# A change to a kernel

A Trainium2 kernel in raw Bass. Each change is traced through the code before it is run; then its result is given, and at the end why.

## The inputs

From the reference program:

~~~python
D_MODEL = 1024
BATCH = 1
SEQ = 512
DEPTH = 2
ATTN_HEAD_DIM = 64
ATTN_HEADS = D_MODEL // 128
ATTN_KV_HEADS = ATTN_HEADS // 4
ROPE_DIM = ATTN_HEAD_DIM // 4
ROPE_THETA = 500000.0
WINDOW = 128
ATTN_BLOCK = 128
MLSTM_HEAD_DIM = 128
MLSTM_HEADS = D_MODEL // 256
MLSTM_CHUNK = 64
CONV_WIDTH = 4
N_EXPERTS = 16
N_GROUPS = 4
EXPERTS_PER_GROUP = N_EXPERTS // N_GROUPS
TOP_K = 2
D_FF_EXPERT = D_MODEL // 2
MOE_BLOCK = 256
EPS = 1e-6
ATTN_Q_W = ATTN_HEADS * ATTN_HEAD_DIM
ATTN_KV_W = ATTN_KV_HEADS * ATTN_HEAD_DIM
MLSTM_W = MLSTM_HEADS * MLSTM_HEAD_DIM
IN_WIDTHS = (ATTN_Q_W, ATTN_KV_W, ATTN_KV_W, 2 * MLSTM_W, MLSTM_W, MLSTM_HEADS, MLSTM_HEADS, MLSTM_W, D_MODEL, D_MODEL)
D_IN = ATTN_Q_W + 2 * ATTN_KV_W + 4 * MLSTM_W + 2 * MLSTM_HEADS + 2 * D_MODEL
kernel_name = "hybrid_swa_mlstm_grouped_moe_trunk"
~~~

The reference program's inputs, by name, type and shape:

~~~text
x: float32 [1, 512, 1024]
c: float32 [1, 1024]
positions: int32 [1, 512]
ada_w: float32 [2, 1024, 6144]
ada_b: float32 [2, 6144]
norm_mix_w: float32 [2, 1024]
norm_ffn_w: float32 [2, 1024]
w_in: float32 [2, 1024, 4872]
b_igate: float32 [2, 4]
b_fgate: float32 [2, 4]
q_norm_w: float32 [2, 64]
k_norm_w: float32 [2, 64]
sinks: float32 [2, 8]
conv_w: float32 [2, 4, 1024]
conv_b: float32 [2, 1024]
mlstm_norm_w: float32 [2, 512]
w_attn_up: float32 [2, 512, 1024]
w_mlstm_up: float32 [2, 512, 1024]
w_out: float32 [2, 1024, 1024]
router_w: float32 [1024, 16]
router_bias: float32 [16]
w_gate: float32 [2, 16, 1024, 512]
w_up: float32 [2, 16, 1024, 512]
w_down: float32 [2, 16, 512, 1024]
~~~

## The kernel

This version passes the check below. Parts that the changes do not touch are left out, as marked.

~~~python
from contextlib import ExitStack
import numpy as np
import concourse.bass as bass
from concourse import mybir
ALU = mybir.AluOpType
ACT = mybir.ActivationFunctionType
F32 = mybir.dt.float32
BF16 = mybir.dt.bfloat16
I32 = mybir.dt.int32
U32 = mybir.dt.uint32
AX = mybir.AxisListType
P = 128
# ... lines 13 to 15 left out
MB = 64
# ... lines 17 to 50 left out
def trunk(nc, x, c, positions, ada_w, ada_b, norm_mix_w, norm_ffn_w, w_in, b_igate, b_fgate,
          q_norm_w, k_norm_w, sinks, conv_w, conv_b, mlstm_norm_w, w_attn_up, w_mlstm_up, w_out,
          router_w, router_bias, w_gate, w_up, w_down, out):
    _, S, D = x.shape
    DEPTH = ada_w.shape[0]
    NT = S // P
    KD = D // P
# ... lines 58 to 63 left out
    DM = 128
    E = router_w.shape[1]
# ... lines 66 to 70 left out
    MAXB = (2 * S + E * (MB - 1)) // MB
    ROWS = (MAXB * MB + P - 1) // P * P
# ... lines 73 to 76 left out
    yd = nc.dram_tensor("expert_results", [ROWS, D], F32).ap()
    xlin = nc.dram_tensor("token_rows", [S, D], F32).ap()
    xsave = nc.dram_tensor("x_kept", [S, D], F32).ap()
    with ExitStack() as ctx:
# ... lines 81 to 83 left out
        xs = sb("x_tokens", [P, NT, D])
        regA = sb("regA", [P, NT * D])
        hT = sb("h_features", [P, KD, S])
        regB = sb("regB", [P, 6 * S])
        regP = sb("regP", [P, 2 * 2 * 512])
        regU = sb("regU", [P, 2 * 516])
        vaug = sb("mlstm_v_and_one", [P, NT, HM, DM + 1])
        merged = sb("merged_features", [P, KD, S])
        xn = regA[:, :].rearrange("p (i d) -> p i d", i=NT)
# ... lines 93 to 96 left out
        qkT = regB[:, :].rearrange("p (c t) -> p c t", c=6)
        hmT = regB[:, 0:4 * S].rearrange("p (c t) -> p c t", c=4)
        num = regB[:, 4 * S:4 * S + HM * (DM + 1)].rearrange("p (h n) -> p h n", h=HM)
        pT = regP[:, :].rearrange("p (b k n) -> p b k n", b=2, k=2)
        ke = regP[:, 0:256].rearrange("p (b n) -> p b n", b=2)
        ex = regP[:, 256:512].rearrange("p (b n) -> p b n", b=2)
        wS = regP[:, 512:768].rearrange("p (b n) -> p b n", b=2)
        icb = regP[:, 768:768 + 2 * (DM + 1)].rearrange("p (b n) -> p b n", b=2)
        cst = regP[:, 1028:1028 + HM * (DM + 1)].rearrange("p (h n) -> p h n", h=HM)
        sqs = regP[:, 1544:1544 + 128]
        prm = regP[0:68, 1024:1024 + P]
        prm2 = regP[0:12, 1700:1700 + 2 * P]
        crow = regP[0:KD, 1024 + P:1024 + 2 * P]
        rt = regP[:, 0:1024]
# ... lines 111 to 114 left out
        conv_u = regU[:, :].rearrange("p (b n) -> p b n", b=2)
        tb = regU[:, 0:1024].rearrange("p (b n) -> p b n", b=2)
        gate_parts = regU[:, 519:519 + S]
        mflat = merged[:, :, :].rearrange("p a b -> p (a b)")
        small = mflat[:, 0:D]
        squares = hT[:, 0:2, :].rearrange("p a b -> p (a b)")
        head_squares = mflat[:, 1024:2048]
        xg = [mflat[0:MB, 0:D], mflat[MB:2 * MB, 0:D]]
        xT = mflat[:, 1024:1024 + KD * MB].rearrange("p (k r) -> p k r", k=KD)
        hsil = mflat[:, 1536:2048]
# ... lines 125 to 130 stand in the diff
        vflat = vaug[:, :, :, :].rearrange("p a b c -> p (a b c)")
        as8 = lambda ap: ap.rearrange("p (k n) -> p k n", k=KD)
        gate_w = [as8(ring[:, 1, :]), as8(ring[:, 3, :]), hT[:, :, :]]
        up_w = [as8(ring[:, 0, :]), as8(ring[:, 4, :]), as8(regA[:, :])]
        down_w = [[ring[:, 2, D * k:D * k + D] for k in range(FC)],
                  [regB[:, D * k:D * k + D] for k in range(FC - 1)] + [vflat[:, 0:D]],
                  [ring[:, 5, D * k:D * k + D] for k in range(FC)]]
        head_w = [as8(ring[:, 0, :]), as8(ring[:, 1, :]), as8(ring[:, 2, :]), hT[:, :, :]]
        ada_home = {"x": as8(xs[:, :, :].rearrange("p i d -> p (i d)")), "A": as8(regA[:, :]), 1: as8(ring[:, 1, :])}
        xtile = regP[:, 1024:2048].rearrange("p (k t) -> p k t", k=KD)
        rl_rows = regU[:, 0:P]
        rwa = regU[:, P:P + KD * 32].rearrange("p (k e) -> p k e", k=KD)
        idx = regU[0:MB, P:P + 32].bitcast(I32)
        idx_at = regU[0:MB, P + 32:P + 34].bitcast(I32)
        logit = regU[:, 448:512]
        lbias = regU[:, P + KD * 32:P + KD * 32 + E]
        mrow = regU[:, 0:1024].rearrange("p (b n) -> p b n", b=2)
        def sum_buf(n):
            buf = regU if n < N_HALVED else regP
            return buf[:, 512 * (n % 2):512 * (n % 2) + 512]
        ident = sb("ident", [P, P])
# ... lines 152 to 164 left out
        io64 = sb("iota64", [P, 64])
        pcol = sb("partition_number", [P, 1])
        nhalf = sb("minus_half", [P, 16])
        pc = sb("param_cols", [P, 96])
# ... lines 169 to 173 left out
        g1bc = sb("g1_rows", [P, D])
        g2bc = sb("g2_rows", [P, 512])
# ... lines 176 to 184 left out
        att = sb("att_small", [P, 2, 32])
# ... lines 186 to 190 left out
        in_block = regU[:, 512:768].bitcast(BF16).rearrange("p (j r) -> p j r", j=2 * NT)
        of_block = regU[:, 768:1024].bitcast(BF16).rearrange("p (j b) -> p j b", j=2 * NT)
        slot_u = sb("slot_index", [P, 2, NT], U32)
# ... lines 194 to 200 stand in the diff
        mix_sems, moe_sems = [], []
        def lsem(name):
# ... lines 203 to 205 left out
        def esem(name):
            s = ctx.enter_context(nc.semaphore(name))
            moe_sems.append(s)
            return s
# ... lines 210 to 218 left out
        head_sum, head_row, head_bc, head_read, param_cols, mod_ready = (gsem(n) for n in (
            "head_sum", "head_row", "head_bc", "head_read", "param_cols", "mod_ready"))
# ... lines 221 to 225 left out
        item_in = {n: lsem(f"{n}_in") for n in ("q", "kv", "mqk0", "mqk1", "mv", "mo", "ga0", "ga1", "ya", "yb",
                                                "gb0", "gb1", "wo0", "wo1")}
        x_kept = gsem("x_kept_out")
        ada_in = {at: lsem(f"ada_in_{at}") for at in ada_home}
        ada_summed, ada_total, ada_read = lsem("ada_summed"), lsem("ada_total"), lsem("ada_read")
        xg_in, y_out, idx_step = [gsem("xg_in0"), gsem("xg_in1")], esem("y_out"), esem("idx_step")
# ... lines 232 to 249 left out
        routed, tables, combined = lsem("routed"), lsem("tables"), esem("combined")
        xt_ready, xt_evac_a, xt_evac_d, gu_ready, sil_ready, hx_ready, ht_ready, ht_evac, y_ready, y_taken = (
# ... lines 252 to 257 stand in the diff
            return ap[bass.ds(l, 1)]
        def cols8(w, l, c0, n):
            return lay(w, l)[:, :, c0:c0 + n].rearrange("a (k p) n -> p (a k) n", p=P)
        SLOT = {"q": 3, "kv": 4, "mqk0": 5, "mqk1": 0, "mv": 1, "mo": 2, "ga0": 3, "ga1": 0, "ya": 1, "yb": 2,
                "gb0": 3, "gb1": 0, "wo0": 4, "wo1": 5}
        COLS = {"q": (AQ, 512), "kv": (AK, 256), "mqk0": (MQK, 512), "mqk1": (MQK + 512, 512), "mv": (MV, 512), "mo": (MO, 512),
# ... lines 264 to 266 left out
        def item(l, name):
# ... lines 268 to 270 left out
            if name in ("wo0", "wo1"):
                r = 512 * int(name[2])
                return slot(name, 4, D), lay(w_out, l)[:, r:r + 512, :].rearrange("a (k p) n -> p (a k) n", p=P)
            return slot(name, 4, D), cols8({"ya": w_attn_up, "yb": w_mlstm_up}[name], l, 0, D)
# ... lines 275 to 281 left out
        def blocks_through(eng, e):
            return eng.value_load(tabs[0:1, bass.ds(e + 32, 1)], min_val=1, max_val=MAXB)
# ... lines 284 to 293 left out
        def wait_reg(eng, sem, value):
            eng.wait_ge(sem, value)
            eng.sem_inc(passed, 1)
# ... lines 297 to 339 left out
        def _(sp):
# ... lines 341 to 359 left out
            with sp.Fori(0, DEPTH) as l:
# ... lines 361 to 366 left out
                sp.dma_start(g2bc[0:64, :], lay(ada_b, l)[:, 5 * D:5 * D + 512].to_broadcast([64, 512])).then_inc(g2_in, 16)
                sp.dma_start(g2bc[64:P, :], lay(ada_b, l)[:, 5 * D + 512:6 * D].to_broadcast([64, 512])).then_inc(g2_in, 16)
                sp.dma_start(xsave.rearrange("(i p) d -> p i d", p=P), xs[:, :, :]).then_inc(x_kept, 16)
# ... lines 370 to 374 left out
                with sp.If(l == 0):
                    sp.wait_ge(zeroed, 2)
                    sp.dma_start(yd.rearrange("(n p) d -> p n d", p=P),
                                 zeros.unsqueeze(1).to_broadcast([P, ROWS // P, D])).then_inc(rows_zeroed, 16)
# ... lines 379 to 404 left out
                def load_down(p, e):
                    if p != 1:
                        sp.dma_start(ring[:, (2, 1, 5)[p], :].rearrange("p (k n) -> p k n", k=FC), of(w_down, l, e)).then_inc(w_dn[p], 16)
                    else:
                        sp.dma_start(regB[:, :].rearrange("p (k n) -> p k n", n=D), of(w_down, l, e)[:, 0:FC - 1, :]).then_inc(w_dn[p], 16)
                        sp.dma_start(down_w[p][FC - 1].unsqueeze(1), of(w_down, l, e)[:, FC - 1:FC, :]).then_inc(w_dn[p], 16)
                def load_expert(p, e):
                    wait_reg(sp, gu_ready, blocks_through(sp, e - BUF))
                    load_gate(p, e)
                    load_up(p, e)
                    wait_reg(sp, y_ready, blocks_through(sp, e - BUF))
# ... lines 416 to 432 left out
                sp.dma_start(xs[:, :, :], xsave.rearrange("(i p) d -> p i d", p=P)).then_inc(x_back, 16)
# ... lines 434 to 445 left out
                sp.wait_ge(xt_ready, 1)
# ... lines 447 to 460 left out
                with sp.If(l < DEPTH - 1):
                    wait_reg(sp, gu_ready, blocks_through(sp, E - 3))
                    load(nxt, "q")
                    load(nxt, "kv")
                    wait_reg(sp, gu_ready, blocks_through(sp, E - 1))
                    wait_reg(sp, y_ready, blocks_through(sp, E - 1))
                with sp.If(l == DEPTH - 1):
                    for i in range(NT):
                        sp.wait_ge(combined, i + 1)
                        sp.dma_start(out[0, P * i:P * i + P, :], xs[:, i, :]).then_inc(out_done, 16)
            sp.wait_ge(out_done, 16 * NT)
        @block.gpsimd
        def _(pool):
            po = nc.gpsimd
# ... lines 475 to 480 left out
            po.memset(wgz[:, :, :], 0.0).then_inc(zeroed, 1)
            pool.wait_ge(zeroed, 1)
            po.memset(cz[:, :, :], 0.0)
            po.memset(zeros, 0.0).then_inc(zeroed, 1)
# ... lines 485 to 498 left out
            po.affine_select(out=triu[:, :], in_=onesb[:, :], compare_op=ALU.is_gt, fill=0.0, base=0,
                             pattern=[[1, P]], channel_multiplier=-1)
            for k in range(8):
                po.memset(thr[:, k:k + 1], float(MB * k) if k else -1.0)
            for g in range(4):
                po.memset(iog[:, g:g + 1], float(g - 8))
            po.iota(pcol[:, :], pattern=[[0, 1]], base=0, channel_multiplier=1, allow_small_or_imprecise_dtypes=True)
            pc_link(po.iota(io64[:, :], pattern=[[1, 64]], base=0, channel_multiplier=0, allow_small_or_imprecise_dtypes=True))
            def power(n, dst, src):
                pool.wait_ge(pow_ask, n)
                w = src.shape[1]
                po.tensor_tensor(dst, src, nhalf[:, 0:w], ALU.pow).then_inc(pow_done, 1)
            def head_power(t):
                for i in range(NT):
                    wait_head(pool, head_sq, t, NT, i + 1)
                    po.tensor_scalar(ss[:, i:i + 1], ss[:, i:i + 1], 1.0 / D, EPS, ALU.mult, ALU.add).then_inc(head_ask, 1)
                    wait_head(pool, head_ask, t, NT, i + 1)
                    po.tensor_tensor(rs[:, i:i + 1], ss[:, i:i + 1], nhalf[:, 0:1], ALU.pow).then_inc(head_pow, 1)
            head_power(0)
            pool.sem_inc(moe_done, 1)
            with pool.Fori(0, DEPTH) as l:
                start_layer(pool, l)
                pool.wait_ge(h1_ready, 2 * NT)
                po.memset(rstack[:, :], 0.0).then_inc(stack_zero, 1)
# ... lines 523 to 526 left out
                for j in range(KD):
                    pool.wait_ge(tb_sum, j + 1)
                    po.tensor_tensor(merged[:, j, :], merged[:, j, :], tb[:, j % 2, :], ALU.add).then_inc(merged_ready, 1)
                for i in range(NT):
                    power(9 + i, rs[:, 4 + i:5 + i], ss[:, 4 + i:5 + i])
                def gather_rows(p, index):
                    po.indirect_dma_start(out=xg[p], out_offset=None, in_=xlin,
                                          in_offset=bass.IndirectOffsetOnAxis(ap=index, axis=0)).then_inc(xg_in[p], 16)
                wait_reg(pool, moe_cleared, l + 1)
                wait_reg(pool, rows_out, l * (16 * NT) + 16 * NT)
                pool.wait_ge(idx_there, 1)
# ... lines 538 to 544 stand in the diff
                    wait_reg(pool, xt_ready, b + 1)
                    with pool.If(b % 2 == 0):
                        po.tensor_copy(idx_at[:, 0:1], idx[:, bass.ds(b + 2, 1)]).then_inc(idx_step, 1)
                        wait_reg(pool, idx_step, b + 1)
                        gather_rows(0, idx_at[:, 0:1])
                    with pool.Else():
# ... lines 551 to 559 stand in the diff
                    head_power(l + 1)
                pool.sem_inc(moe_done, 1)
        @block.scalar
        def _(act):
            ac = nc.scalar
            act.dma_start(xs[:, :, :], x.rearrange("a (i p) d -> p (a i) d", p=P)).then_inc(x_in, 16)
            act.wait_ge(c_cols, 1)
            ac.activation(cz[:, :, 0], ps[2][:, 0:KD], ACT.Silu).then_inc(act_const, 1)
            def square(t, i):
                ac.activation(head_squares, xs[:, i, :], ACT.Square, accum_out=ss[:, i:i + 1]).then_inc(head_sq, 1)
            def normalise(t, i):
                wait_head(act, head_pow, t, NT, i + 1)
                ac.activation(xn[:, i, :], xs[:, i, :], ACT.Copy, scale=rs[:, i:i + 1]).then_inc(head_xn, 1)
            def h1_evac(i):
                act.wait_ge(h1_ready, 2 * i + 1)
                for k in range(4):
                    ins = ac.activation(hT[:, k, P * i:P * i + P], h1_bank(i, 0)[:, P * k:P * k + P], ACT.Identity, scale=A1[:, k:k + 1],
                                        bias=modc[:, k:k + 1])
                ins.then_inc(h1_low, 1)
# ... lines 579 to 590 left out
            normalise(0, NT - 1)
            head_rows(0)
            act.sem_inc(moe_done, 1)
# ... lines 594 to 603 stand in the diff
                    ac.activation(qk_rows[:, i, 0:512], bank[:, :], ACT.Copy)
                    if i >= 1:
                        act.wait_ge(qk_sq, i)
                    ac.activation(small[:, 0:512], bank[:, :], ACT.Square).then_inc(free, 1)
                    if i == 0:
                        h1_evac(2)
                        h1_evac(3)
                    bank, free = ready(act, "kv", i)
# ... lines 612 to 645 left out
                def att_exp(u):
                    n, g = u // HKV, u % HKV
                    lo = 0 if n else P
# ... lines 649 to 734 left out
                for i in range(NT):
# ... lines 736 to 738 left out
                    ac.activation(squares, xs[:, i, :], ACT.Square, accum_out=ss[:, 4 + i:5 + i]).then_inc(ffn_sq, 1)
# ... lines 740 to 744 left out
                    act.dma_start(xlin[P * i:P * i + P, :], xn[:, i, :]).then_inc(rows_out, 16)
                act.wait_ge(z_there, 1)
                ac.activation(rt[:, 0:64], logit, ACT.Exp, scale=-1.0).then_inc(z_there, 1)
# ... lines 748 to 754 stand in the diff
                                             scale=A2[:, k:k + 1], bias=modc[:, 24 + k:25 + k])
                    last.then_inc(xt_evac_a, 1)
                def silu_():
                    ac.activation(hsil[64:P, :], ps[3][0:64, :], ACT.Silu).then_inc(sil_ready, 1)
                def h_evac():
                    ac.activation(hxT[:, :, :].rearrange("p k r -> p (k r)"), ps[4][:, 0:FC * MB], ACT.Copy).then_inc(ht_evac, 1)
                def store_rows(b):
                    wait_reg(act, y_taken, b + 2)
                    for h in range(2):
                        act.dma_start(yd[bass.ds(b * MB, MB), 512 * h:512 * h + 512], yb[64 * h:64 * h + 64, :]).then_inc(y_out, 16)
                act.wait_ge(xt_ready, 1)
                xt_act()
                act.wait_ge(gu_ready, 1)
                silu_()
                act.wait_ge(xt_ready, 2)
# ... lines 770 to 776 stand in the diff
                    xt_act()
# ... lines 778 to 784 stand in the diff
                    for i in range(NT):
                        act.wait_ge(combined, i + 1)
                        square(l + 1, i)
# ... lines 788 to 796 stand in the diff
            te = nc.tensor
            pe.wait_ge(c_in, 16)
            pe.wait_ge(pool_const, 2)
            te.transpose(ps[2][:, 0:KD], crow, ident[0:KD, 0:KD]).then_inc(c_cols, 1)
# ... lines 801 to 808 left out
                    ins = te.matmul(bank[:, q:q + 1], rows[:, P * q:P * q + P], ones[:, 0:1], start=True, stop=True)
                return ins
# ... lines 811 to 818 stand in the diff
                        pe.wait_ge(head_in[j], 16)
                        if j >= 2:
# ... lines 821 to 831 left out
            param_columns(0)
# ... lines 833 to 835 left out
            with pe.Fori(0, DEPTH) as l:
# ... lines 837 to 853 left out
                def h1_transposes(i):
                    wait_reg(pe, head_xn, l * NT + i + 1)
                    if i >= 2:
                        pe.wait_ge(h1_low, i - 1)
                        pe.wait_ge(h1_high, i - 1)
                    for k in range(KD):
                        ins = te.transpose(h1_bank(i, k // 4)[:, P * (k % 4):P * (k % 4) + P], xn[:, i, P * k:P * k + P], ident[:, :])
                        if k % 4 == 3:
                            ins.then_inc(h1_ready, 1)
                def token_group(name, i, w):
                    arrived(pe, name)
                    bank = take(name, i)
                    wv = slot(name, 8, w)
                    for k in range(KD):
                        ins = te.matmul(bank[:, 0:w], hT[:, k, P * i:P * i + P], wv[:, k, :], start=(k == 0), stop=(k == KD - 1))
                    ins.then_inc(pj_ready, 1)
                def feature_group(name, m, rhs, kn, w):
                    part = name if w == D else f"{name}{m // (w // P)}"
# ... lines 872 to 874 left out
                    c0 = P * (m % (w // P))
                    for k in range(kn):
# ... lines 877 to 891 stand in the diff
                    g = k % 4
                    ins = te.matmul(bank[32 * g:32 * g + 32, :], wgz[:, k, :], hT[:, k, :], start=(k < 4), stop=(k >= 4))
                ins.then_inc(pj_ready, 1)
                def qk_transposes(i):
                    pe.wait_ge(qk_ready, i + 1)
                    for name, c0, n in (("qT", 0, 4), ("kT", 4, 2)):
                        bank = take(name, i)
                        for m in range(n):
                            ins = te.transpose(bank[:, P * m:P * m + P], qk_rows[:, i, P * (c0 + m):P * (c0 + m) + P], ident[:, :])
# ... lines 901 to 921 left out
                def att_ptrans(u):
# ... lines 923 to 926 left out
                    for kb in range(0 if n else 1, 2):
                        for h in range(4):
                            ins = te.transpose(att_t[kb][:, P * h:P * h + P], prob[:, u % 2, h, P * kb:P * kb + P], ident[:, :])
# ... lines 930 to 963 left out
                for h in range(HM):
                    bank = take("mubc", h)
                    te.matmul(bank[:, :], ident[0:HM, h:h + 1].to_broadcast([HM, P]), rows4[:, 5, :], start=True, stop=True).then_inc(pj_ready, 1)
# ... lines 967 to 1085 left out
                nb = te.value_load(tabs[0:1, 47:48], min_val=E, max_val=MAXB)
                start_experts(pe, l)
                nb1 = te.value_load(tabs[0:1, 48:49], min_val=E - 1, max_val=MAXB - 1)
                rows_before = [te.value_load(tabs[0:1, 50 + p:51 + p], min_val=0, max_val=DEPTH * 16 * (MAXB // 2 + 1)) for p in range(2)]
                def x_transposes(p):
                    for k in range(KD):
                        ins = te.transpose(ps[(2, 6)[k % 2]][:, MB * k:MB * k + MB], xg[p][:, P * k:P * k + P],
                                           ident[MB * p:MB * p + MB, MB * p:MB * p + MB])
                    ins.then_inc(xt_ready, 1)
                def gate_up(p):
# ... lines 1096 to 1099 left out
                    ins.then_inc(gu_ready, 1)
                def h_transposes(b):
                    wait_reg(pe, hx_ready, b + 1)
                    for k in range(FC):
                        ins = te.transpose(ps[4][:, MB * k:MB * k + MB], hx[:, P * k:P * k + P], ident[0:MB, 0:MB])
                    ins.then_inc(ht_ready, 1)
                def down(p):
# ... lines 1107 to 1110 left out
                    ins.then_inc(y_ready, 1)
                def in_buffer(e, products, sems, each, held):
# ... lines 1113 to 1115 left out
                    with pe.If(e % BUF == 0):
                        there(0)
                    with pe.Else():
                        with pe.If(e % BUF == 1):
# ... lines 1120 to 1124 left out
                pe.wait_ge(xt_evac_a, 1)
                pe.wait_ge(xt_evac_d, 1)
                pe.wait_ge(w_gu[0], 32)
# ... lines 1128 to 1133 stand in the diff
                    e0 = te.value_load(tabs[0:1, bass.ds(b, 1)], min_val=0, max_val=E - 1)
                    pe.wait_ge(xt_evac_a, b + 2)
                    pe.wait_ge(xt_evac_d, b + 2)
                    in_buffer(e1, gate_up, w_gu, (32, 32, 32), (0, 0, 0))
                    with pe.If(b % 2 == 0):
# ... lines 1139 to 1141 left out
                        wait_reg(pe, xg_in[1], rows_before[1] + (b // 2) * 16 + 32)
                        x_transposes(1)
                    pe.wait_ge(ht_evac, b + 1)
# ... lines 1145 to 1157 stand in the diff
            ve = nc.vector
            cstep = [0]
            def clink(ins):
# ... lines 1161 to 1164 left out
            clink(ve.tensor_tensor(fold[:, :], ident[:, 0:E], ident[:, 32:32 + E], ALU.add))
            clink(ve.tensor_tensor(fold[:, :], fold[:, :], ident[:, 64:64 + E], ALU.add))
            clink(ve.tensor_tensor(fold[:, :], fold[:, :], ident[:, 96:96 + E], ALU.add))
# ... lines 1168 to 1176 left out
            def hlink(ins):
                hn[0] += 1
                ins.then_inc(head_step, 1)
                dve.wait_ge(head_step, hn[0])
# ... lines 1181 to 1188 stand in the diff
                ve.sem_inc(mod_ready, 1)
            head_cols(0)
            ve.sem_inc(head_read, 1)
            for j in range(HEAD_ADA):
                dve.wait_ge(head_bc, j + 1)
                hlink(ve.tensor_copy(modc[:, 4 * j:4 * j + 4], ps[2 + j % 2][:, 0:4]))
# ... lines 1195 to 1197 left out
            def h1_evac(i):
                dve.wait_ge(h1_ready, 2 * i + 2)
                for k in range(4, KD):
                    ins = ve.tensor_scalar(hT[:, k, P * i:P * i + P], h1_bank(i, 1)[:, P * (k - 4):P * (k - 4) + P], A1[:, k:k + 1], modc[:, k:k + 1],
                                           ALU.mult, ALU.add)
# ... lines 1203 to 1209 stand in the diff
            for f in range(HALF):
                ins = ve.tensor_scalar(rt[:, 64:96].rearrange("p (i f) -> p i f", f=HALF)[:, :, f], rt[:, 4:8], float(inv[f]), None, ALU.mult)
            hlink(ins)
            parts, rest = [], 2.0 * np.pi
            for bits in (8, 8, 8):
                e = np.floor(np.log2(rest)) - (bits - 1)
                parts.append(float(np.floor(rest / 2.0 ** e) * 2.0 ** e))
                rest -= parts[-1]
            parts.append(float(rest))
            BIG = 12582912.0
            hlink(ve.tensor_copy(rt[:, 96:128], rt[:, 64:96]))
            for off, shift, last in ((64, 0.0, 0.0), (96, 0.25, float(np.pi / 2))):
                a, k = rt[:, off:off + 32], rt[:, 128:160]
                hlink(ve.tensor_scalar(k, a, float(1.0 / (2.0 * np.pi)), shift, ALU.mult, ALU.add))
                hlink(ve.tensor_scalar(k, k, BIG, None, ALU.add))
                hlink(ve.tensor_scalar(k, k, -BIG, None, ALU.add))
                for part in parts:
                    hlink(ve.scalar_tensor_tensor(a, k, -part, a, ALU.mult, ALU.add))
# ... lines 1228 to 1233 stand in the diff
                asks = [0]
                def link(ins):
                    n[0] += 1
                    ins.then_inc(dve_step, 1)
                    dve.wait_ge(dve_step, n[0])
# ... lines 1239 to 1242 left out
                def mod_chunk(n):
# ... lines 1244 to 1251 left out
                    elif j in (10, 11):
                        r = 64 * (j - 10)
                        wait_reg(dve, g2_in, l * 32 + 32)
                        link(ve.tensor_tensor(g2bc[r:r + 64, :], bank[r:r + 64, :], g2bc[r:r + 64, :], ALU.add))
# ... lines 1256 to 1258 left out
                    if not ahead and j == 9:
                        link(ve.tensor_tensor(modc[:, 24:40], modc[:, 24:40], pc[:, 80:96], ALU.add))
                        link(ve.scalar_tensor_tensor(A2[:, :], modc[:, 32:40], 1.0, pc[:, 72:80], ALU.add, ALU.mult))
# ... lines 1262 to 1320 left out
                def att_max(u):
                    nb_, g = u // HKV, u % HKV
                    lo = 0 if nb_ else P
# ... lines 1324 to 1335 left out
                def att_norm(u):
                    nb_ = u // HKV
                    lo = 0 if nb_ else P
# ... lines 1339 to 1415 left out
                def m_state(u):
# ... lines 1417 to 1424 left out
                    kv = ps[6 + u % 2][:, 0:DM + 1]
# ... lines 1426 to 1433 left out
                def m_finish(c_):
# ... lines 1435 to 1448 left out
                    ve.tensor_tensor(mo, mo, fin[:, 8:12].unsqueeze(2).to_broadcast([P, HM, DM]), ALU.mult).then_inc(hm_ready, 1)
# ... lines 1450 to 1466 left out
                for i in range(NT):
                    bank, free = ready(dve, "hmT", i)
                    ve.tensor_tensor(hmT[:, :, P * i:P * i + P], bank[:, :].rearrange("p (h t) -> p h t", h=HM),
                                     wmc[:, :].unsqueeze(2).to_broadcast([P, HM, P]), ALU.mult).then_inc(free, 1)
# ... lines 1471 to 1492 left out
                for i in range(NT):
                    for h in range(2):
# ... lines 1495 to 1497 left out
                        ve.tensor_tensor(xs[:, i, 512 * h:512 * h + 512], xs[:, i, 512 * h:512 * h + 512], regP[:, 0:512], ALU.add).then_inc(x_upd, 1)
# ... lines 1499 to 1567 left out
                cmp, nbk, cum, base, cnt = r(532, 128), r(660, 16), r(676, 16), r(692, 16), r(708, 64)
                by_token = lambda a: a.rearrange("p (i e) -> p i e", e=E)
                link(ve.tensor_tensor(cmp.rearrange("p (e k) -> p e k", k=8), bank[:, 64:80].unsqueeze(2).to_broadcast([P, E, 8]),
                                      thr[:, :].unsqueeze(1).to_broadcast([P, E, 8]), ALU.is_gt))
                link(ve.tensor_reduce(nbk, cmp.rearrange("p (e k) -> p e k", k=8), AX.X, ALU.add))
                link(ve.tensor_tensor_scan(cum, ones[:, 0:E], nbk, 0.0, ALU.mult, ALU.add))
                link(ve.tensor_tensor(base, cum, nbk, ALU.subtract))
                link(ve.scalar_tensor_tensor(by_token(cnt), base.unsqueeze(1).to_broadcast([P, NT, E]), float(MB), by_token(bank[:, 0:64]),
                                             ALU.mult, ALU.add))
                lo, hi = r(776, 4), r(772, 4)
                link(ve.scalar_tensor_tensor(ms, cnt, 1.0, one, ALU.add, ALU.mult))
                ve.tensor_reduce(hi, by_token(ms), AX.X, ALU.max)
                link(ve.tensor_reduce(lo, by_token(ms), AX.X, ALU.add))
                link(ve.tensor_tensor(lo, lo, hi, ALU.subtract))
                block, row = r(780, 2 * NT), r(788, 2 * NT)
                link(ve.tensor_scalar(block, r(772, 2 * NT), 1.0 / MB, 0.5 / MB - 0.5 - 1.0 / MB, ALU.mult, ALU.add))
                link(ve.tensor_scalar(block, block, BIG, None, ALU.add))
                link(ve.tensor_scalar(block, block, -BIG, None, ALU.add))
                link(ve.scalar_tensor_tensor(row, block, -float(MB), r(772, 2 * NT), ALU.mult, ALU.add))
                ve.scalar_tensor_tensor(in_block, io64[:, :].unsqueeze(1).to_broadcast([P, 2 * NT, 64]), 1.0,
                                        row.unsqueeze(2).to_broadcast([P, 2 * NT, 64]), ALU.add, ALU.is_equal)
                at_block, at_tile = of_block[:, :, 0:32], of_block[:, :, 32:64]
                link(ve.tensor_tensor(at_block, io64[:, 0:32].unsqueeze(1).to_broadcast([P, 2 * NT, 32]),
                                      block.unsqueeze(2).to_broadcast([P, 2 * NT, 32]), ALU.is_equal))
                link(ve.tensor_tensor(at_tile.rearrange("p (k i) b -> p k i b", k=2), at_block.rearrange("p (k i) b -> p k i b", k=2),
                                      io64[:, 0:NT].unsqueeze(1).unsqueeze(3).to_broadcast([P, 2, NT, 32]), ALU.mult))
# ... lines 1594 to 1596 left out
                link(ve.tensor_copy(r(800, 32)[0:MB], ps[7][0:MB, P:P + 32]))
                link(ve.scalar_tensor_tensor(idx[:, :], ps[7][0:MB, P + 32:P + 64], float(P), r(800, 32)[0:MB], ALU.mult, ALU.add))
                ve.sem_inc(idx_there, 1)
                tb32, first = regP[0:1, 1152:1664], regP[0:1, 1664:1696]
                link(ve.tensor_tensor(tb32.rearrange("p (b e) -> p b e", e=E), cum[0:1, :].unsqueeze(1).to_broadcast([1, 32, E]),
                                      io64[0:1, 0:32].unsqueeze(2).to_broadcast([1, 32, E]), ALU.is_le))
# ... lines 1603 to 1608 stand in the diff
                ve.sem_inc(tables, 1)
                half = rows_seen[:, 2:3]
                link(ve.tensor_scalar(half, cum[0:1, E - 1:E], 0.5, -0.25, ALU.mult, ALU.add))
# ... lines 1612 to 1614 left out
                link(ve.tensor_scalar(rows_seen[:, 3:4], cum[0:1, E - 1:E], 16.0, 16.0, ALU.mult, ALU.add))
                link(ve.tensor_tensor(rows_seen[:, 3:4], rows_seen[:, 3:4], half, ALU.subtract))
                for k, at in ((1, hi), (0, lo)):
                    ins = ve.tensor_scalar(slot_u[:, k, :], at, 1.0, None, ALU.subtract)
                link(ins)
                for k, at in enumerate((lo, hi)):
                    link(ve.tensor_tensor(by_token(big), by_token(ms), at.unsqueeze(2).to_broadcast([P, NT, E]), ALU.is_equal))
                    link(ve.tensor_tensor(big, big, s_, ALU.mult))
                    link(ve.tensor_reduce(wsel[:, k, :], by_token(big), AX.X, ALU.add))
                link(ve.tensor_tensor(red, wsel[:, 0, :], wsel[:, 1, :], ALU.add))
                link(ve.reciprocal(red, red))
                link(ve.tensor_tensor(wsel[:, :, :], wsel[:, :, :], red.unsqueeze(1).to_broadcast([P, 2, NT]), ALU.mult))
# ... lines 1627 to 1681 stand in the diff
_INS = ["x", "c", "positions", "ada_w", "ada_b", "norm_mix_w", "norm_ffn_w", "w_in", "b_igate", "b_fgate",
        "q_norm_w", "k_norm_w", "sinks", "conv_w", "conv_b", "mlstm_norm_w", "w_attn_up", "w_mlstm_up",
        "w_out", "router_w", "router_bias", "w_gate", "w_up", "w_down"]
# ... lines 1685 to 1697 left out
~~~

## The check

Each version is built for the chip and then run in the instruction-level simulator with its race detector on. The run must end, and the outputs must be finite and agree with the reference within bounds. A version can fail by a data race, a semaphore race, a deadlock, NaN or inf, wrong values, a read of memory that it has not written, or a refusal by the build. The simulator fills memory that was never written with NaN and refuses most reads of bytes that still belong to an earlier tile. The race detector takes semaphore waits and drains, with what follows from them, as order. Queue order serves between TensorE's matmuls and transposes, except in the row-tile case below; on another engine it does not order a compute instruction's write after an earlier compute instruction's read, whatever the distance. It also counts as data races, when nothing orders them, two engines on one PSUM bank and 32-partition quadrant, reads included; two matmuls from different row tiles of one tiling mode into one bank and quadrant; and two Pool instructions in which different Q7 cores both read or both write the same 16 partitions, the cores being counted from each operand's start partition. A wait on an engine's compute instruction covers its earlier compute instructions. Most reads of SBUF or PSUM bytes last written under another tensor's name are refused, padding included.

## Change 1, to the kernel above

~~~diff
--- before.py
+++ after.py
@@ -125,6 +125,10 @@
         hx = mflat[0:MB, 2048:2560]
         hxT = mflat[:, 2560:2560 + FC * MB].rearrange("p (k r) -> p k r", k=FC)
         yb = mflat[:, 3072:3584]
+        kept = [mflat[:, 3584:4096], yb]
+        picks = regU[:, 512:1024].rearrange("p (i a r) -> p i a r", i=NT, a=2)
+        pick_part = [regP[:, 512 * k:512 * k + 512].rearrange("p (i a r) -> p i a r", i=NT, a=2) for k in range(2)]
+        pickT = [regP[:, 512 * a:512 * a + 512] for a in range(2)]
         rows4 = mflat[0:HM, D:D + 6 * S].rearrange("p (r t) -> p r t", r=6)
         zeros = vaug[:, :, :, :].rearrange("p a b c -> p (a b c)")[:, 0:D]
         yg = [hT[:, :, :].rearrange("p a b -> p (a b)").rearrange("p (i d) -> p i d", i=NT), xn]
@@ -194,7 +198,11 @@
         wsel = sb("gate_weights", [P, 2, NT])
         tabs = sb("block_tables", [1, 64], I32)
         rows_seen = tabs[0:1, 56:60].bitcast(F32)
+        kept_at = att[:, 0, 0:16].rearrange("p (a k i) -> p a k i", a=2, k=2)
+        kept_from = att[:, 0, 16:17]
+        wfar = att[:, 1, 0:8].rearrange("p (k i) -> p k i", k=2)
         ps = [ctx.enter_context(nc.psum_tensor(f"bank{b}", [P, 512], F32)) for b in range(8)]
+        kept_bank = [ps[0:2], ps[2:4], ps[6:8], ps[0:2]]
         pj = ps[0:2]
         att_s = [ps[2], ps[3]]
         att_t = [ps[4], ps[5]]
@@ -252,6 +260,8 @@
             esem(n) for n in ("xt_ready", "xt_evac_a", "xt_evac_d", "gu_ready", "sil_ready", "hx_ready",
                               "ht_ready", "ht_evac", "y_ready", "y_taken"))
         w_gu = [esem(f"w_gate_up{p}") for p in range(BUF)]
+        picks_built, picks_turned, picks_taken, kept_ready, kept_read = (esem(n) for n in (
+            "picks_built", "picks_turned", "picks_taken", "kept_ready", "kept_read"))
         DN = (16, 32, 16)
         out_done, passed = gsem("out_done"), gsem("passed")
         def lay(ap, l):
@@ -538,7 +548,6 @@
                 gather_rows(0, idx[:, 0:1])
                 gather_rows(1, idx[:, 1:2])
                 pool.wait_ge(tables, 1)
-                nb = po.value_load(tabs[0:1, 47:48], min_val=E, max_val=MAXB)
                 nb1 = po.value_load(tabs[0:1, 48:49], min_val=E - 1, max_val=MAXB - 1)
                 start_experts(pool, l)
                 with pool.Fori(0, nb1) as b:
@@ -551,9 +560,10 @@
                         po.tensor_copy(idx_at[:, 1:2], idx[:, bass.ds(b + 2, 1)]).then_inc(idx_step, 1)
                         wait_reg(pool, idx_step, b + 1)
                         gather_rows(1, idx_at[:, 1:2])
-                for k in range(2):
-                    wait_reg(pool, y_out, (nb if k else blocks_through(po, E - 2)) * 32 + 32)
-                    for i in range(NT):
+                nb2 = po.value_load(tabs[0:1, 49:50], min_val=E - 2, max_val=MAXB - 2)
+                wait_reg(pool, y_out, nb2 * 32 + 32)
+                for i in range(NT):
+                    for k in range(2):
                         po.indirect_dma_start(out=yg[k][:, i, :], out_offset=None, in_=yd,
                                               in_offset=bass.IndirectOffsetOnAxis(ap=slot_u[:, k, i:i + 1], axis=0)).then_inc(yg_in[k][i], 16)
                 with pool.If(l < DEPTH - 1):
@@ -594,10 +604,10 @@
             start_layer(act, 0)
             act.wait_ge(mod_ready, 1)
             h1_evac(0)
-            h1_evac(1)
             act.wait_ge(angles, 1)
             ac.activation(sinr[:, :, :].rearrange("p i f -> p (i f)"), rt[:, 64:96], ACT.Sin).then_inc(act_const, 1)
             ac.activation(cosr[:, :, :].rearrange("p i f -> p (i f)"), rt[:, 96:128], ACT.Sin).then_inc(act_const, 1)
+            h1_evac(1)
             with act.Fori(0, DEPTH) as l:
                 for i in range(NT):
                     bank, free = ready(act, "q", i)
@@ -748,7 +758,7 @@
                 act.wait_ge(tables, 1)
                 nb = ac.value_load(tabs[0:1, 47:48], min_val=E, max_val=MAXB)
                 start_experts(act, l)
-                nb1 = ac.value_load(tabs[0:1, 48:49], min_val=E - 1, max_val=MAXB - 1)
+                nb2 = ac.value_load(tabs[0:1, 49:50], min_val=E - 2, max_val=MAXB - 2)
                 def xt_act():
                     for k in range(0, KD, 2):
                         last = ac.activation(xT[:, k, :], ps[2][:, MB * k:MB * k + MB], ACT.Identity,
@@ -770,7 +780,7 @@
                 xt_act()
                 act.wait_ge(ht_ready, 1)
                 h_evac()
-                with act.Fori(0, nb1) as b:
+                with act.Fori(0, nb2) as b:
                     act.wait_ge(gu_ready, b + 2)
                     silu_()
                     act.wait_ge(xt_ready, b + 3)
@@ -778,7 +788,12 @@
                     act.wait_ge(ht_ready, b + 2)
                     h_evac()
                     store_rows(b)
-                store_rows(nb1)
+                act.wait_ge(gu_ready, nb)
+                silu_()
+                act.wait_ge(xt_ready, nb + 1)
+                xt_act()
+                act.wait_ge(ht_ready, nb)
+                h_evac()
                 with act.If(l < DEPTH - 1):
                     start_layer(act, l + 1)
                     wait_reg(act, mod_ready, l + 2)
@@ -788,9 +803,10 @@
                         wait_head(act, head_sq, l + 1, NT, i + 1)
                         if i:
                             normalise(l + 1, i - 1)
-                        if i >= 2:
-                            h1_evac(i - 2)
+                        if i == 2:
+                            h1_evac(0)
                     normalise(l + 1, NT - 1)
+                    h1_evac(1)
                 act.sem_inc(moe_done, 1)
         @block.tensor
         def _(pe):
@@ -811,8 +827,8 @@
             def param_columns(t):
                 wait_head(pe, params_in, t, 7 * 16, 7 * 16)
                 for r in range(2):
-                    te.transpose(ps[2][:, P + 16 * r:P + 16 * r + 12], prm2.rearrange("t (p r) -> t r p", r=2)[:, r, :], ident[0:12, 0:12])
-                te.transpose(ps[2][:, 0:68], prm, ident[0:68, 0:68]).then_inc(param_cols, 1)
+                    te.transpose(ps[7][:, P + 16 * r:P + 16 * r + 12], prm2.rearrange("t (p r) -> t r p", r=2)[:, r, :], ident[0:12, 0:12])
+                te.transpose(ps[7][:, 0:68], prm, ident[0:68, 0:68]).then_inc(param_cols, 1)
             def head_mods():
                 for j in range(HEAD_ADA + 1):
                     if j < HEAD_ADA:
@@ -877,15 +893,16 @@
                         ins = te.matmul(bank[:, :], wv[:, k, c0:c0 + P], rhs[:, k, :], start=(k == 0), stop=(k == kn - 1))
                     ins.then_inc(pj_ready, 1)
                 h1_transposes(0)
-                h1_transposes(1)
                 for i in range(NT):
                     pe.wait_ge(h1_low, i + 1)
                     pe.wait_ge(h1_high, i + 1)
                     token_group("q", i, 512)
                     if i == 0:
+                        h1_transposes(1)
                         h1_transposes(2)
+                    token_group("kv", i, 256)
+                    if i == 0:
                         h1_transposes(3)
-                    token_group("kv", i, 256)
                 bank = take("gates")
                 wait_reg(pe, spreads_in, l * 8 * 16 + 8 * 16)
                 for k in range(KD):
@@ -1128,6 +1145,11 @@
                 gate_up(0)
                 wait_reg(pe, xg_in[1], rows_before[1] + 16)
                 x_transposes(1)
+                pe.wait_ge(picks_built, 1)
+                for a in range(2):
+                    for i in range(NT):
+                        ins = te.transpose(ps[a][:, P * i:P * i + P], picks[:, i, a, :].unsqueeze(1).to_broadcast([P, 2, MB]), ident[:, :])
+                ins.then_inc(picks_turned, 1)
                 h_transposes(0)
                 with pe.Fori(0, nb1) as b:
                     e1 = te.value_load(tabs[0:1, bass.ds(b + 1, 1)], min_val=0, max_val=E - 1)
@@ -1145,13 +1167,30 @@
                     pe.wait_ge(y_taken, b + 1)
                     in_buffer(e0, down, w_dn, DN, HELD)
                     h_transposes(b + 1)
+                with pe.If(l < DEPTH - 1):
+                    param_columns(l + 1)
                 pe.wait_ge(ht_evac, nb)
                 pe.wait_ge(y_taken, nb)
                 last = (E - 1) % BUF
                 wait_reg(pe, w_dn[last], (l + 1) * (HELD[last] * DN[last]))
                 down(last)
-                with pe.If(l < DEPTH - 1):
-                    param_columns(l + 1)
+                def kept_rows(i, a):
+                    for h in range(2):
+                        ins = te.matmul(kept_bank[i][h][:, :], pickT[a][64 * h:64 * h + 64, P * i:P * i + P], kept[a][64 * h:64 * h + 64, :],
+                                        start=(a == 0), stop=(a == 1))
+                    if a == 1:
+                        ins.then_inc(kept_ready, 1)
+                pe.wait_ge(picks_taken, 1)
+                kept_rows(0, 0)
+                kept_rows(1, 0)
+                pe.wait_ge(y_taken, nb + 1)
+                kept_rows(0, 1)
+                kept_rows(1, 1)
+                for i in (2, 3):
+                    if i == 3:
+                        pe.wait_ge(kept_read, 1)
+                    kept_rows(i, 0)
+                    kept_rows(i, 1)
                 pe.sem_inc(moe_done, 1)
         @block.vector
         def _(dve):
@@ -1181,8 +1220,8 @@
             def head_cols(t):
                 wait_head(dve, param_cols, t, 1, 1)
                 ve.tensor_copy(pc[:, 72:96].rearrange("p (m r) -> p m r", r=2),
-                               ps[2][:, P:P + 32].rearrange("p (r m) -> p m r", r=2)[:, 0:12, :])
-                hlink(ve.tensor_copy(pc[:, 0:68], ps[2][:, 0:68]))
+                               ps[7][:, P:P + 32].rearrange("p (r m) -> p m r", r=2)[:, 0:12, :])
+                hlink(ve.tensor_copy(pc[:, 0:68], ps[7][:, 0:68]))
             def head_mod(raw):
                 hlink(ve.tensor_tensor(modc[:, 0:16], raw, pc[:, 52:68], ALU.add))
                 hlink(ve.scalar_tensor_tensor(A1[:, :], modc[:, 8:16], 1.0, pc[:, 0:8], ALU.add, ALU.mult))
@@ -1203,7 +1242,6 @@
                 ins.then_inc(h1_high, 1)
             start_layer(dve, 0)
             h1_evac(0)
-            h1_evac(1)
             dve.wait_ge(pos_in, 16)
             hlink(ve.tensor_copy(rt[:, 4:8], rt[:, 0:4].bitcast(I32)))
             inv = np.power(np.float32(THETA), -(np.arange(0, ROPE, 2, dtype=np.float32) / np.float32(ROPE)), dtype=np.float32)
@@ -1228,6 +1266,7 @@
                 hlink(ve.tensor_scalar(a, a, last, None, ALU.add))
                 hlink(ve.tensor_scalar(a, a, 3.1415925, -3.1415925, ALU.min, ALU.max))
             ve.sem_inc(angles, 1)
+            h1_evac(1)
             dve.wait_ge(act_const, 3)
             with dve.Fori(0, DEPTH) as l:
                 n = [0]
@@ -1603,6 +1642,7 @@
                 link(ve.tensor_reduce(first, tb32.rearrange("p (b e) -> p b e", e=E), AX.X, ALU.add))
                 ve.tensor_copy(tabs[0:1, 0:32], first)
                 ve.tensor_copy(tabs[0:1, 32:48], cum[0:1, :])
+                ve.tensor_scalar(tabs[0:1, 49:50], cum[0:1, E - 1:E], 2.0, None, ALU.subtract)
                 link(ve.tensor_scalar(tabs[0:1, 48:49], cum[0:1, E - 1:E], 1.0, None, ALU.subtract))
                 link(ve.tensor_tensor(rows_seen[:, 0:2], rows_seen[:, 0:2], rows_seen[:, 2:4], ALU.add))
                 link(ve.tensor_copy(tabs[0:1, 50:52], rows_seen[:, 0:2]))
@@ -1627,55 +1667,112 @@
                 start_experts(dve, l)
                 nb = ve.value_load(tabs[0:1, 47:48], min_val=E, max_val=MAXB)
                 nb1 = ve.value_load(tabs[0:1, 48:49], min_val=E - 1, max_val=MAXB - 1)
+                nb2 = ve.value_load(tabs[0:1, 49:50], min_val=E - 2, max_val=MAXB - 2)
                 def xt_dve():
                     for k in range(1, KD, 2):
                         last = ve.tensor_scalar(xT[:, k, :], ps[6][:, MB * k:MB * k + MB], A2[:, k:k + 1], modc[:, 24 + k:25 + k], ALU.mult, ALU.add)
                     last.then_inc(xt_evac_d, 1)
-                def y_row():
-                    ve.tensor_tensor(yb, ps[5][:, :], g2bc[:, :], ALU.mult).then_inc(y_taken, 1)
+                def y_row(to):
+                    ve.tensor_tensor(to, ps[5][:, :], g2bc[:, :], ALU.mult).then_inc(y_taken, 1)
+                def h_row():
+                    ve.tensor_tensor(hx, ps[3][64:P, :], hsil[64:P, :], ALU.mult).then_inc(hx_ready, 1)
+                def build_picks():
+                    link(ve.tensor_scalar(kept_from, cum[:, E - 1:E], float(MB), -2.0 * MB, ALU.mult, ALU.add))
+                    for k, at in enumerate((lo, hi)):
+                        for a in range(2):
+                            ve.tensor_scalar(kept_at[:, a, k, :], at, kept_from, 1.0 + MB * a, ALU.subtract, ALU.subtract)
+                        ins = ve.scalar_tensor_tensor(wfar[:, k, :], at, kept_from, wsel[:, k, :], ALU.is_le, ALU.mult)
+                    link(ins)
+                    for k in range(2):
+                        for i in range(NT):
+                            for a in range(2):
+                                ins = ve.tensor_scalar(pick_part[k][:, i, a, :], io64[:, :], kept_at[:, a, k, i:i + 1], wsel[:, k, i:i + 1],
+                                                       ALU.is_equal, ALU.mult)
+                    link(ins)
+                    ve.tensor_tensor(picks[:, :, :, :], pick_part[0], pick_part[1], ALU.add).then_inc(picks_built, 1)
                 ve.sem_inc(y_taken, 1)
                 ve.sem_inc(y_out, 32)
                 dve.wait_ge(xt_ready, 1)
                 xt_dve()
+                build_picks()
                 dve.wait_ge(sil_ready, 1)
-                ve.tensor_tensor(hx, ps[3][64:P, :], hsil[64:P, :], ALU.mult).then_inc(hx_ready, 1)
+                h_row()
                 dve.wait_ge(xt_ready, 2)
                 xt_dve()
-                with dve.Fori(0, nb1) as b:
+                dve.wait_ge(picks_turned, 1)
+                for a in range(2):
+                    ins = ve.tensor_copy(pickT[a], ps[a][:, :])
+                ins.then_inc(picks_taken, 1)
+                with dve.Fori(0, nb2) as b:
                     dve.wait_ge(sil_ready, b + 2)
                     dve.wait_ge(ht_ready, b + 1)
-                    ve.tensor_tensor(hx, ps[3][64:P, :], hsil[64:P, :], ALU.mult).then_inc(hx_ready, 1)
+                    h_row()
                     dve.wait_ge(xt_ready, b + 3)
                     xt_dve()
                     dve.wait_ge(y_ready, b + 1)
                     dve.wait_ge(y_out, b * 32 + 32)
-                    y_row()
-                dve.wait_ge(y_ready, nb)
-                dve.wait_ge(y_out, nb * 32)
-                y_row()
-                def combine(k, i):
+                    y_row(yb)
+                dve.wait_ge(sil_ready, nb)
+                dve.wait_ge(ht_ready, nb1)
+                h_row()
+                dve.wait_ge(xt_ready, nb + 1)
+                xt_dve()
+                dve.wait_ge(y_ready, nb1)
+                y_row(kept[0])
+                def far(k, i):
                     dve.wait_ge(yg_in[k][i], l * 16 + 16)
-                    hlink(ve.scalar_tensor_tensor(xs[:, i, :], yg[k][:, i, :], wsel[:, k, i:i + 1], xs[:, i, :], ALU.mult, ALU.add))
+                    hlink(ve.scalar_tensor_tensor(xs[:, i, :], yg[k][:, i, :], wfar[:, k, i:i + 1], xs[:, i, :], ALU.mult, ALU.add))
+                def near(i):
+                    dve.wait_ge(kept_ready, i + 1)
+                    for h in range(2):
+                        ins = ve.tensor_tensor(xs[:, i, 512 * h:512 * h + 512], xs[:, i, 512 * h:512 * h + 512], kept_bank[i][h][:, :], ALU.add)
+                    hlink(ins)
+                    ve.sem_inc(kept_read, 1)
+                def last_row():
+                    dve.wait_ge(y_ready, nb)
+                    dve.wait_ge(y_out, nb2 * 32 + 32)
+                    y_row(kept[1])
+                def whole():
+                    ve.sem_inc(combined, 1)
                 ve.sem_clear(head_step)
                 with dve.If(l < DEPTH - 1):
                     hn[0] = 0
                     head_cols(l + 1)
                     head_mod(modn[:, :])
-                    for i in range(NT):
-                        combine(0, i)
-                    for i in range(NT):
-                        combine(1, i)
-                        ve.sem_inc(combined, 1)
+                    far(0, 0)
+                    far(1, 0)
+                    last_row()
+                    far(0, 1)
+                    near(0)
+                    whole()
+                    near(1)
+                    near(2)
+                    far(1, 1)
+                    whole()
+                    near(3)
                     start_layer(dve, l + 1)
                     h1_evac(0)
+                    for i in (2, 3):
+                        far(0, i)
+                        far(1, i)
+                        whole()
                     h1_evac(1)
                 with dve.If(l == DEPTH - 1):
                     hn[0] = 0
-                    for i in range(NT):
-                        combine(0, i)
-                    for i in range(NT):
-                        combine(1, i)
-                        ve.sem_inc(combined, 1)
+                    far(0, 0)
+                    far(1, 0)
+                    last_row()
+                    far(0, 1)
+                    near(0)
+                    whole()
+                    far(1, 1)
+                    near(1)
+                    whole()
+                    for i in (2, 3):
+                        far(0, i)
+                        far(1, i)
+                        near(i)
+                        whole()
                 dve.sem_inc(moe_done, 1)
 def program(nc, args):
     trunk(nc, *args)
~~~

### Trace

1. Hunks, in the diff's order.
- Views: `kept` (mflat 3584:4096 and `yb`), `picks` (regU 512:1024), `pick_part` and `pickT` (regP 0:1024), `kept_at`, `kept_from`, `wfar` in `att`, and `kept_bank` over banks 0,1 / 2,3 / 6,7 / 0,1.
- Five new `esem` semaphores.
- Pool: one wait `y_out >= nb2*32+32`, then gathers with i outer and k inner into `yg[k][:, i, :]`.
- Scalar: `h1_evac(1)` moved after the two Sin calls; the loop runs nb2 trips with an unstored tail; `h1_evac(0)` at i == 2 and `h1_evac(1)` at the end.
- Tensor: `param_columns` uses bank 7 and comes before the last down; h1 transposes are spread out; picks are transposed; `kept_rows` is added.
- Vector: head_cols reads bank 7; `h1_evac(1)` is later; tabs[49]; `build_picks`; nb2 loop; `far`/`near`/`last_row` replace `combine`, and in the non-final layer `h1_evac(0)` moves ahead of part of them.

2. Do the new views clobber live data? `kept[0]` ends at 4096 = KD*S. It is clear of hx (2048:2560), hxT (2560:2816) and yb (3072:3584). `picks` covers in_block and of_block, whose products reached DVE in `ps[7][0:MB, P:P + 32]` before `idx_there`. idx ends at column 160 and idx_at at 162, so neither meets 512. `pick_part[1]` covers `cum`, `hi` and `lo` if `r` indexes rt. Their last reads are in the `kept_from` instruction and the kept_at/wfar group after it, each followed by a `link` before the part writes. This closes.

3. Is the pick arithmetic right? `at` is slot+1 and kept_from = 64*cum-128 = 64*nb2. For slot 64*nb2+5, a=0: at - kept_from - 1 = 5, which matches io64 column 5. For a=1 the subtrahend is 65, so block nb-1 maps to 0..63. wfar keeps the weight only where slot+1 <= 64*nb2. Far and near rows are therefore disjoint. The broadcast transpose puts the 64 pick rows on partitions 0:64 and again on 64:128, matching the two halves of `kept[a]`.

4. Counts. y_taken: 1 initially, nb2 in the loop, 1 for kept[0], giving nb2+2 = nb, as `pe.wait_ge(y_taken, nb)` asks; last_row makes nb+1. ht_evac: 1 + nb2 + 1 = nb. xt_ready reaches nb+1, and both consumers wait for it. `y_out`: 32 + 32*nb2, as Pool and last_row ask. Blocks nb2 and nb1 are never stored, and far weights for them are zero. yd was zero-filled in layer 0, so the gather finds finite data.

5. May the gathers overwrite hT and regA, which are the weights of expert 14 (14 % 3 = 2)? Every expert has a block, because thr[0] = -1, so expert 14's last block is at most nb2. The store of block nb2-1 follows down(nb2-1), which Tensor issues after gate_up(nb2) in the same trip. With nb = 16, nb2 = 14: store 13 follows gate_up of block 14. Closed by the chain y_ready, y_taken, y_out.

6. Banks. kept_rows(0, a) uses banks 0,1 after `picks_taken`. kept_rows(1, a) uses banks 2,3. ACT's last bank 2 read precedes its ht_evac nb, and DVE's last bank 3 read precedes y_taken nb. kept_rows(2, a) uses banks 6,7 after y_taken nb+1, and DVE's xt_dve and head_cols both precede last_row. kept_rows(3, a) reuses 0,1 after `kept_read`. Within every bank h fixes the row tile: h=0 starts at partition 0 and h=1 at 64, in different banks. The earlier x transposes into bank 2, possibly at row 64, are ordered through ACT's evacuation.

7. Start of a layer. Tensor now issues q(0), transposes 1 and 2, kv(0), transposes 3. Transposes 2 wait for h1_low and h1_high of 1, transposes 3 for 2. ACT and DVE do `h1_evac(1)` before entering the loop, and ACT's wait for the q product is met by q(0), before transposes 2. No cycle shows. DVE's evacuations 2 and 3 are in left-out lines.

8. Now the layer boundary on DVE for l = 0. The printed order is far(0,0), far(1,0), last_row, far(0,1), near(0), whole, near(1), near(2), far(1,1), whole, near(3), `start_layer(dve, l + 1)`, `h1_evac(0)`, and only then far(0,2), far(1,2), whole, far(0,3), far(1,3), whole, h1_evac(1). Can `h1_evac(0)` run this early? ACT's normalise(1,0) stands at i == 1 and needs combined 2, which the two `whole()` calls supply. Tensor's transposes 0 need head_xn 5. So the evacuation starts with combined at 2, and there is no deadlock there.

9. Which bytes does it write? `ve.tensor_scalar(hT[:, k, P * i:P * i + P], ...)` for k in 4..7 with i = 0: flat hT columns 2048:2176, 2560:2688, 3072:3200 and 3584:3712. Who else owns them? `yg = [hT[:, :, :].rearrange("p a b -> p (a b)").rearrange("p (i d) -> p i d", i=NT), xn]` gives yg[0][:, 2, :] = flat 2048:3072 and yg[0][:, 3, :] = 3072:4096. These are the destinations of gathers (k=0, i=2) and (k=0, i=3).

10. Is a gather ordered before that write? DVE has waited for yg_in[0][0], yg_in[1][0], yg_in[0][1] and yg_in[1][1]. The waits on yg_in[0][2] and yg_in[0][3] are inside `far(0, i)`, after h1_evac(0). Pool issued those gathers before head_power(l + 1), and head_power leads through head_pow to h1_ready. Does that chain supply an order? It orders only the issue. The Trainium skill's DMA page says only the full completion increment shows that data has landed, and that two DMAs through one engine or queue are not ordered. The gathers for i = 2 and 3 are also issued after those waited for. So the DVE write and the DMA writes to the same hT bytes are unordered.

11. Does ACT have the same trouble? Its h1_evac(0) writes k 0..3, columns 0:128, inside yg[0][:, 0:2, :]. It runs at i == 2 after combined 3, and far(0,0) and far(0,1) are long done. That half closes. The DVE half, with k 4..7, is the one that collides.

12. What if the gathers landed first anyway? far(0,2) would then multiply wfar by normalised h1 columns instead of gathered rows in 256 of 1024 features, and far(0,3) likewise. If a gather landed later, the next layer's hT would be damaged. Either way the values are damaged too. The left-out start_layer body is generic, is called with (dve, l + 1), and even a wait there could not preserve the rows far(0,2) still has to read.

13. Weighing. Counts, banks, picks and the reduced stores close. The fault on every schedule is DVE's `h1_evac(0)` ahead of `far(0, 2)` and `far(0, 3)`, on hT bytes that unawaited gathers write. The race detector should meet it at the end of layer 0, before wrong outputs can be compared. The forecast is a data race, with wrong values as the second possibility.

Verdict before the run: it fails with a data race (chance of passing: 4 in 100).

### Result

The version was refused by the build.

~~~text
AssertionError: matmul: the stationary operand (lhsT) lowers to [[1032, 128], [0, 2], [1, 64]], which must be a [K, M] pattern with exactly one free dimension (got 3 dims including the partition dim); slice or rearrange lhsT so its free dims merge (the compiler back end: "RHS AP can only have one free dimension")
  line 1792, in kernel: program(nc, args)
  line 1778, in program: trunk(nc, *args)
  line 811, in trunk: @block.tensor
  line 1151, in _: ins = te.transpose(ps[a][:, P * i:P * i + P], picks[:, i, a, :].unsqueeze(1).to_broadcast([P, 2, MB]), ident[:, :])
~~~

## Trying a fix

The message prints the stationary operand of the picks transpose as [[1032, 128], [0, 2], [1, 64]]: 128 partitions, then two free dimensions. `unsqueeze(1).to_broadcast([P, 2, MB])` makes the step-0 pair, which cannot merge with the 64 unit-step columns. The operand must have one. Both partition halves of `pickT` still need copies, so here each half gets its own transpose of the plain 64-column view; a doubled `picks` would need 1024 columns.

The refusal hid steps 9 and 10: DVE's `h1_evac(0)` writes `hT` before `far(0, 2)` and `far(0, 3)` await their gathers. It must follow them.

`build_picks` also calls `link` after `start_experts`; `dve_step` restarts each layer, so it is likely cleared from there on. `hlink` with `head_step` is what later code there uses.

~~~diff
--- before.py
+++ after.py
@@ -1149,5 +1149,6 @@
                 for a in range(2):
                     for i in range(NT):
-                        ins = te.transpose(ps[a][:, P * i:P * i + P], picks[:, i, a, :].unsqueeze(1).to_broadcast([P, 2, MB]), ident[:, :])
+                        for h in range(2):
+                            ins = te.transpose(ps[a][64 * h:64 * h + 64, P * i:P * i + P], picks[:, i, a, :], ident[:, :])
                 ins.then_inc(picks_turned, 1)
                 h_transposes(0)
@@ -1678,10 +1679,12 @@
                     ve.tensor_tensor(hx, ps[3][64:P, :], hsil[64:P, :], ALU.mult).then_inc(hx_ready, 1)
                 def build_picks():
-                    link(ve.tensor_scalar(kept_from, cum[:, E - 1:E], float(MB), -2.0 * MB, ALU.mult, ALU.add))
+                    ve.sem_clear(head_step)
+                    hn[0] = 0
+                    hlink(ve.tensor_scalar(kept_from, cum[:, E - 1:E], float(MB), -2.0 * MB, ALU.mult, ALU.add))
                     for k, at in enumerate((lo, hi)):
                         for a in range(2):
                             ve.tensor_scalar(kept_at[:, a, k, :], at, kept_from, 1.0 + MB * a, ALU.subtract, ALU.subtract)
                         ins = ve.scalar_tensor_tensor(wfar[:, k, :], at, kept_from, wsel[:, k, :], ALU.is_le, ALU.mult)
-                    link(ins)
+                    hlink(ins)
                     for k in range(2):
                         for i in range(NT):
@@ -1689,5 +1692,5 @@
                                 ins = ve.tensor_scalar(pick_part[k][:, i, a, :], io64[:, :], kept_at[:, a, k, i:i + 1], wsel[:, k, i:i + 1],
                                                        ALU.is_equal, ALU.mult)
-                    link(ins)
+                    hlink(ins)
                     ve.tensor_tensor(picks[:, :, :, :], pick_part[0], pick_part[1], ALU.add).then_inc(picks_built, 1)
                 ve.sem_inc(y_taken, 1)
@@ -1751,10 +1754,10 @@
                     whole()
                     near(3)
-                    start_layer(dve, l + 1)
-                    h1_evac(0)
                     for i in (2, 3):
                         far(0, i)
                         far(1, i)
                         whole()
+                    start_layer(dve, l + 1)
+                    h1_evac(0)
                     h1_evac(1)
                 with dve.If(l == DEPTH - 1):
~~~

Each transpose now has 128 partitions and 64 unit-step columns, and the two outputs fill both halves of banks 0 and 1. All gathers have landed and been read before `h1_evac(0)`, and ACT's waits on `combined` need nothing after it, so no cycle appears. `head_step` is cleared again before the tail, so its counts hold. The main risk is a further fault in left-out bank choices or buffer lifetimes that the refusal hid. Chance of passing: 60 in 100.

The patched version was refused by the build.

~~~text
DOES NOT COMPILE: (Matmult: I-2894)Source Kernel "kernel:"File "kernel.py",line 1152 [INTERNAL_ERROR] [NCC_IBIR151] PSUM partition on transpose matrix multiplication outputs must be 0, got partition 64 instead!
[cut]
~~~

### A second try, on top of the first

The first try's view was accepted, but its patch fell short: the stationary operand now has one free dimension, yet the output slice it introduced is illegal for a transpose. The message, which is cut, says that a transpose's PSUM output must start at partition 0 and that it got 64, at line 1152. That is `ps[a][64 * h:64 * h + 64, ...]` with h = 1. The second copy has to be on partitions 64 to 127, because `kept_rows` pairs that half of `pickT` with the same half of `kept`.

An ordinary matmul with `ident` as the moving operand computes the same `picks.T @ ident`, and the gates' matmul already writes at `bank[32 * g:32 * g + 32, :]`, so a nonzero start partition is legal there. Each write is a complete group on its own columns, with `start` and `stop` both set. The other printed transposes all start at partition 0.

~~~diff
--- before.py
+++ after.py
@@ -1150,5 +1150,5 @@
                     for i in range(NT):
                         for h in range(2):
-                            ins = te.transpose(ps[a][64 * h:64 * h + 64, P * i:P * i + P], picks[:, i, a, :], ident[:, :])
+                            ins = te.matmul(ps[a][64 * h:64 * h + 64, P * i:P * i + P], picks[:, i, a, :], ident[:, :], start=True, stop=True)
                 ins.then_inc(picks_turned, 1)
                 h_transposes(0)
~~~

Contraction is over 128 partitions and each output is 64 by 128, so the shapes agree, and the products with ones and zeros reproduce the picks. A later `start=True` clears only written-bits, never the finished columns beside it. All eight writes per bank use full rows, so no two row tiles meet. What remains is the risk of a race or a wrong value in later parts, which neither refused build has reached. Chance of passing: 66 in 100.

The patched version passed the check.

The build accepts the patched version and the simulator finds no fault; it was not run on a chip. The patch cures the refusal with two matmuls per pick tile. `h1_evac(0)` now also follows `far(1, 2)` and `far(1, 3)`, which read `xn`, so it is ordered after more than its bytes in `hT` need. This takes back one part of the change: before it, `h1_evac(0)` stood after every `combine`. That move and the `hlink` swap, a guess at left-out clearing, were not tested alone.

## Why change 1 failed

Change 1 was refused under one build rule and the first try under another, each stated by a message. The stationary operand must have exactly one free dimension, so a zero-step repeat of a block of several columns does not lower. A float32 transpose's PSUM output, as here, must start at partition 0; an ordinary float32 matmul's output need not, and the gates' matmul already relied on that. Before the change, the printed transposes took views with one free dimension as data, the stepped view of `prm2` included, and wrote from partition 0.

The trace in hindsight. Step 3 went wrong. It said that "The broadcast transpose puts the 64 pick rows on partitions 0:64 and again on 64:128" and checked only the values, assuming that the operand was legal for TensorE. Writing out its steps would have shown two free dims that cannot merge. The kept `ident[0:HM, h:h + 1].to_broadcast([HM, P])` is a useful contrast: as a stationary operand it has a single free dim, step 0 and count 128.

Step 13 repeats the error where it counts the picks among what closes, and its forecast of a data race missed the refusal: the race detector never ran on the failing version. The race of steps 8 to 12 was therefore not shown by a run, but the printed code bears it out. `h1_evac(0)` writes hT columns inside `yg[0][:, 2, :]` and `yg[0][:, 3, :]` before `far(0, 2)` and `far(0, 3)` wait for those gathers. The patched version puts it after both.

To carry over. When a change feeds a new view to a transpose or as a matmul's stationary operand, write out its [step, count] pairs and check that everything after the partition dim merges into one. A zero-step repeat of a multi-column block does not merge. Check the output too: a float32 transpose has to write PSUM from partition 0.
